# Transformer block: differential attention, routed experts, Fourier and neighbourhood mixing

A Trainium2 kernel in Tile, and a series of changes to it. Each change is traced through the code, then its result is given.

The kernel runs one block over 512 tokens of width 1024. Differential attention over two groups of four heads comes first, and its projections and other side work are interleaved as Python generators through `Fill`. A loop over 16 experts then gathers up to 96 tokens each from `xs_d`, computes gate, up and down products, and stores 96 rows per expert in `y_d`, the last expert's after a `tc.If` that handles experts with more tokens. Indirect gathers fetch those rows into `yg` and `combined` adds them into `XP`, after which a second mixer with context keys, neighbourhood attention and a Fourier branch follows. Most matmuls take fp16 high and low halves made by `hilo`, raw weights pass through six `slot` buffers, PSUM is divided into the tags `mm`, `tp` and `sc`, and Tile orders the engines by the accesses to each tile.

## The inputs

The reference program's inputs, by name, type and shape:

~~~text
x: float32 [1, 512, 1024]
norm_mix: float32 [1, 1024]
norm_ffn: float32 [1, 1024]
da_w_in: float32 [1, 1024, 3072]
da_q_norm: float32 [1, 64]
da_k_norm: float32 [1, 64]
da_lambda_q1: float32 [1, 64]
da_lambda_k1: float32 [1, 64]
da_lambda_q2: float32 [1, 64]
da_lambda_k2: float32 [1, 64]
da_subln: float32 [1, 128]
da_w_out: float32 [1, 1024, 1024]
nsa_w_in: float32 [0, 1024, 1840]
nsa_q_norm: float32 [0, 64]
nsa_k_norm: float32 [0, 3, 64]
nsa_cmp_pos: float32 [0, 2, 32, 64]
nsa_cmp_w1: float32 [0, 2, 2048, 256]
nsa_cmp_w2: float32 [0, 2, 256, 64]
nsa_w_out: float32 [0, 1024, 1024]
gdn_w_in: float32 [0, 1024, 4112]
gdn_conv_w: float32 [0, 4, 3072]
gdn_a_log: float32 [0, 8]
gdn_dt_bias: float32 [0, 8]
gdn_out_norm: float32 [0, 128]
gdn_w_out: float32 [0, 1024, 1024]
lru_w_in: float32 [0, 1024, 2048]
lru_conv_w: float32 [0, 4, 1024]
lru_conv_b: float32 [0, 1024]
lru_w_a: float32 [0, 4, 256, 256]
lru_b_a: float32 [0, 1024]
lru_w_x: float32 [0, 4, 256, 256]
lru_b_x: float32 [0, 1024]
lru_lambda: float32 [0, 1024]
lru_w_out: float32 [0, 1024, 1024]
moe_w_group: float32 [1, 1024, 4]
moe_b_group: float32 [1, 4]
moe_w_router: float32 [1, 1024, 16]
moe_b_router: float32 [1, 16]
moe_w_gate: float32 [1, 16, 1024, 512]
moe_w_up: float32 [1, 16, 1024, 512]
moe_w_down: float32 [1, 16, 512, 1024]
c_2: float32 [1, 1024]
ctx_2: float32 [1, 256, 1024]
c_ctx_2: float32 [1024]
norm_g_2: float32 [1, 1024]
w_ada_2: float32 [1, 1024, 3072]
b_ada_2: float32 [1, 3072]
w_in_2: float32 [1, 1024, 3072]
w_four_2: float32 [1, 512, 512]
q_norm_g_2: float32 [1, 64]
k_norm_g_2: float32 [1, 64]
rel_bias_2: float32 [1, 8, 15, 31]
w_out_2: float32 [1, 1024, 1024]
~~~

## The kernel

This version passes the check below. Parts that the changes do not touch are left out, as marked.

~~~python
import math
from contextlib import ExitStack
import numpy as np
import concourse.bass as bass
import concourse.tile as tile
from concourse import mybir
from concourse._compat import with_exitstack
F16 = mybir.dt.float16
F32 = mybir.dt.float32
I32 = mybir.dt.int32
AF = mybir.ActivationFunctionType
ALU = mybir.AluOpType
AX = mybir.AxisListType
PSUM = bass.MemoryType.PSUM
DRAM = bass.MemoryType.DRAM
P = 128
T = 512
D = 1024
NT = 4
KD = 8
EPS = 1e-6
NEG = -1e30
SW = 256.0
NE = 16
CAP = 96
NHALF = 257
def _table(items):
    t, n = {}, 0
    for name, w in items:
        t[name] = (n, n + w)
        n += w
    return t, n
COLS, NSMALL = _table((("qg", 1), ("kg", 1), ("subln", 1), ("q2g", 1), ("k2g", 1), ("g2", 8), ("cx", 8), ("cc", 8),
                       ("bada", 24), ("lam", 256), ("rb", 20), ("wr", 160), ("gffn", 8)))
CC, NCST = _table((("ident", 128), ("tri", 128), ("iota", CAP), ("tokid", 4), ("g16", NE), ("e96", NE), ("sel", 2),
# ... lines 36 to 39 left out
    def put(name, a):
        c[:, CC[name][0]:CC[name][1]] = np.broadcast_to(np.asarray(a, np.float32), (P, CC[name][1] - CC[name][0]))
# ... lines 42 to 74 left out
def _window(rel):
    q = np.arange(P)
    k = np.arange(256)
    dr = k[None, :] % 8 - q[:, None] % 8 + 7
    dc = np.clip(k[None, :] // 8 - 8 - q[:, None] // 8, -15, 15) + 15
    return rel[:, dr, dc].transpose(1, 0, 2).reshape(P, 8 * 256)
@with_exitstack
def block_kernel(ctx: ExitStack, tc: tile.TileContext, a, out, dbg=None):
    nc = tc.nc
    const = ctx.enter_context(tc.tile_pool(name="const", bufs=1))
    big = ctx.enter_context(tc.tile_pool(name="big", bufs=1))
    wk = ctx.enter_context(tc.tile_pool(name="wk", bufs=1))
    tiny = ctx.enter_context(tc.tile_pool(name="tiny", bufs=3))
    psm = ctx.enter_context(tc.tile_pool(name="psm", bufs=4, space=PSUM))
    pst = ctx.enter_context(tc.tile_pool(name="pst", bufs=2, space=PSUM))
    pss = ctx.enter_context(tc.tile_pool(name="pss", bufs=2, space=PSUM))
    dram = ctx.enter_context(tc.tile_pool(name="dram", bufs=1, space=DRAM))
    def bank(kind, name):
        return {"mm": psm, "tp": pst, "sc": pss}[kind].tile([P, 512], F32, tag=kind, name=name)
    def slot(name):
        return big.tile([P, 4096], F32, tag="slot", bufs=6, name=name)
    def xslot(name):
        return big.tile([P, 4096], F32, tag="x", name=name)
    def w4(name, dt=F32):
        t = wk.tile([P, D], F32, tag="w4", bufs=5, name=name)
        return t if dt == F32 else t.bitcast(dt)
    def w2(name):
        return wk.tile([P, 512], F32, tag="w2", bufs=5, name=name)
    def sqt(name):
        return wk.tile([P, 512], F32, tag="sq", bufs=2, name=name)
    def h15(name):
        return wk.tile([P, 768], F16, tag="h15", bufs=5, name=name)
    def mm(o, lhsT, rhs, start, stop):
        nc.tensor.matmul(o, lhsT=lhsT, rhs=rhs, start=start, stop=stop)
    def mm3(o, lh, ll, rh, rl, first, last):
        mm(o, lh, rh, first, False)
        mm(o, lh, rl, False, False)
        mm(o, ll, rh, False, last)
    def stt(o, in0, sc, in1, op0=ALU.mult, op1=ALU.add):
        nc.vector.scalar_tensor_tensor(o, in0, sc, in1, op0=op0, op1=op1)
    def hilo(h, l, src, scale=1.0):
        nc.scalar.activation(h, src, AF.Copy, scale=scale)
        if isinstance(scale, float) and scale == 1.0:
            nc.vector.tensor_tensor(l, src, h, op=ALU.subtract)
        else:
            stt(l, src, scale, h, op1=ALU.subtract)
    x_in = xslot("x_in").rearrange("p (t d) -> p t d", t=NT)
    cst = const.tile([P, NCST], F32, name="cst")
    gmixB = w4("gmixB")
    sm = const.tile([P, NSMALL], F32, name="sm")
    nc.sync.dma_start(x_in[:, 0, :], a["x"][0:P, :])
    nc.sync.dma_start(gmixB, a["norm_mix"].partition_broadcast(P))
    nc.sync.dma_start(cst, a["cst"])
    for t in range(1, NT):
        nc.sync.dma_start(x_in[:, t, :], a["x"][t * P:(t + 1) * P, :])
    def S(name, i=0, n=1):
        lo = COLS[name][0]
        return sm[:, lo + i:lo + i + n]
    def K(name, i=0, n=None):
        lo, hi = CC[name]
        return cst[:, lo + i:(hi if n is None else lo + i + n)]
    ident = K("ident")
    mhalf = const.tile([P, 8], F32, name="mhalf")
    nc.gpsimd.memset(mhalf, -0.5)
    def load(src, name, width=4096, parts=1, q=None):
        t = slot(name)
        v = t[:, :width].rearrange("p (k n) -> p k n", k=src.shape[1])
        n = src.shape[1] // parts
        for i in range(parts):
            (q or nc.sync).dma_start(v[:, i * n:(i + 1) * n], src[:, i * n:(i + 1) * n])
        return t
    def cols(w, c):
        return w[:, c * 512:(c + 1) * 512].rearrange("(k p) n -> p k n", p=P)
    def rsqrt(ss, n, mult, eps, name):
        u = tiny.tile([P, n], F32, tag=f"rs{n}", name=name + "u")
        nc.vector.tensor_scalar(u, ss, mult, eps, op0=ALU.mult, op1=ALU.add)
        r = tiny.tile([P, n], F32, tag=f"rr{n}", name=name + "r")
        nc.gpsimd.tensor_tensor(r, u, mhalf[:, :n], op=ALU.pow)
        return r
    def row_rstd(src, name):
        ss = tiny.tile([P, 1], F32, tag="ss", name=name + "ss")
        junk = sqt(name + "j").bitcast(F16)
        nc.scalar.activation(junk, src, AF.Square, accum_out=ss)
        return rsqrt(ss, 1, 1.0 / D, EPS, name)
    def transpose_to(o, in_, n=P):
        nc.tensor.transpose(o, in_, ident[:n, :n])
    def flip_rows(src, h, l, t, nm, scale):
        for g in range(2):
            pt = bank("tp", f"{nm}{t}{g}")
            for k in range(4):
                transpose_to(pt[:, k * P:(k + 1) * P], src[:, (g * 4 + k) * P:(g * 4 + k + 1) * P])
            o = (slice(None), slice(g * 4, g * 4 + 4), slice(t * P, (t + 1) * P))
            hilo(h[o], l[o], pt.rearrange("p (k t) -> p k t", k=4), scale)
    class Fill:
        def __init__(self, gen, total):
            self.gen, self.total, self.done, self.live = gen, total, 0, True
        def step(self, n=1):
            for _ in range(n):
                if self.live:
                    try:
                        next(self.gen)
                        self.done += 1
                    except StopIteration:
                        self.live = False
        def upto(self, frac):
            while self.live and self.done < frac * self.total:
                self.step()
        def drain(self):
            while self.live:
                self.step()
    def run_all(*gens):
        for g in gens:
            for _ in g:
                pass
    class Weights:
        def __init__(self, src, name, scale=SW, parts=1, pieces=4, width=4096, dst=None, q=None):
            self.r = load(src, name, width, parts, q)
            self.s = dst
            self.name, self.scale, self.pieces, self.width, self.i = name, scale, pieces, width, 0
        def piece(self, n=1):
            for _ in range(n):
                if self.i == self.pieces:
                    return
                if self.s is None:
                    self.s = big.tile([P, 2, 4096], F16, tag="spl", bufs=2, name=self.name + "s")
                w = self.width // self.pieces
                c = slice(self.i * w, (self.i + 1) * w)
                hilo(self.s[:, 0, c], self.s[:, 1, c], self.r[:, c], self.scale)
                self.i += 1
        @property
        def w(self):
            self.piece(self.pieces)
            v = self.s.rearrange("p v (k n) -> p v k n", n=512)
            return v[:, 0], v[:, 1]
    DQ = 1.0 / (64.0 * SW)
    def heads_norm(ps, o, name, desc):
        sq = sqt(name + "sq")
        nc.scalar.activation(sq, ps, AF.Square)
        ss = tiny.tile([P, 8], F32, tag="ss8", name=name + "ss8")
        nc.vector.reduce_sum(ss, sq.rearrange("p (h d) -> p h d", d=64), axis=AX.X)
        r = rsqrt(ss, 8, 1.0 / 64, EPS / (desc * desc), name)
        nc.vector.tensor_tensor(o.rearrange("p (h d) -> p h d", d=64), ps.rearrange("p (h d) -> p h d", d=64),
                                r[:, :, None].to_broadcast([P, 8, 64]), op=ALU.mult)
    def pairs_T(nats, gain, th, tl, name):
        n = len(nats) * P
        for j in range(4):
            pt = bank("tp", f"{name}p{j}")
            for t, nat in enumerate(nats):
                transpose_to(pt[:, t * P:(t + 1) * P], nat[:, j * P:(j + 1) * P])
            hilo(th[:, j, :n], tl[:, j, :n], pt[:, :n], gain(j))
            yield
    def project(ah, al, t, w, name, kk=range(KD), every=KD):
        ps = bank("mm", name)
        s = slice(t * P, (t + 1) * P)
        for i, k in enumerate(kk):
            mm3(ps, ah[:, k, s], al[:, k, s], w[0][:, k, :], w[1][:, k, :], k == kk[0], k == kk[-1])
            if i % every == every - 1 and k != kk[-1]:
                yield
        return ps
    def proj_heads(ah, al, n, w, gain, th, tl, desc, nm, nxt, every, late):
        nats = []
        for t in range(n):
            if t % 2 == 0:
                pair = w4(f"{nm}nat{t}")
            nat = pair[:, (t % 2) * 512:(t % 2) * 512 + 512]
            ps = yield from project(ah, al, t, w.w, f"{nm}{t}", every=every)
            if t == 0 and late:
                yield from late.pop()
            heads_norm(ps, nat, f"{nm}{t}", desc)
            if nxt:
                nxt.piece(-(-4 // n))
            nats.append(nat)
            yield
        late.append(pairs_T(nats, gain, th, tl, nm))
    def proj_plain(ah, al, n, w, evac, nm, nxt, every, late):
        for t in range(n):
            ps = yield from project(ah, al, t, w.w, f"{nm}{t}", every=every)
            if t == 0 and late:
                yield from late.pop()
            evac(t, ps)
            if nxt:
                nxt.piece(-(-4 // n))
            yield
    hT = slot("hT").bitcast(F16).rearrange("p (v k t) -> p v k t", v=2, k=KD)
    hTh, hTl = hT[:, 0], hT[:, 1]
    W = {}
# ... lines 261 to 272 left out
    lp = const.tile([P, 2], F32, name="lp")
    lj = const.tile([P, 64], F32, name="lj")
# ... lines 275 to 277 left out
    le = const.tile([P, 2], F32, name="le")
    nc.scalar.activation(le, lp, AF.Exp)
    lamv = const.tile([P, 2], F32, name="lamv")
    nc.vector.memset(lamv[:, 0:1], 256.0)
    lt = const.tile([P, 1], F32, name="lt")
    nc.vector.tensor_sub(lt, le[:, 0:1], le[:, 1:2])
    nc.vector.tensor_scalar(lamv[:, 1:2], lt, 0.2, -256.0, op0=ALU.add, op1=ALU.mult)
    gq = const.tile([P, 8], F32, name="gq")
    gk = const.tile([P, 8], F32, name="gk")
# ... lines 287 to 290 left out
    g2 = const.tile([P, 2], F32, name="g2s")
    nc.vector.tensor_scalar_mul(g2, S("q2g", 0, 2), 16.0)
    wog = const.tile([P, 1], F32, name="wog")
    nc.vector.tensor_scalar_mul(wog, S("subln"), 0.8 * SW)
    tri = const.tile([P, P], F16, name="tri")
    nc.vector.tensor_copy(tri, K("tri"))
    ones = const.tile([P, P], F16, name="ones")
    nc.gpsimd.memset(ones, 1.0)
    tokid = const.tile([P, 4], F16, name="tokid")
    nc.vector.tensor_copy(tokid, K("tokid"))
    misc = const.tile([P, 1152], F32, tag="misc", name="misc_a")
    master = misc[:, :512]
    nc.gpsimd.dma_start(master, a["master"])
    wrg = const.tile([P, KD, 20], F32, name="wrg")
# ... lines 305 to 307 left out
    QK = [None, None]
# ... lines 309 to 321 left out
        def evac(t, ps):
            hilo(vh[:, t, :], vl[:, t, :], ps, 1.0 / SW)
        yield from proj_plain(hTh, hTl, NT, W[f"v{hf}"], evac, f"v{hf}", nxt, every, late)
    def qkslot(hf):
        QK[hf] = slot(f"qk{hf}").bitcast(F16).rearrange("p (v j t) -> p v j t", v=4, j=4)
    def attention(hf, fill):
# ... lines 328 to 332 left out
        def scores(h, i):
            n = P * (i + 1)
            nm = f"{hf * 4 + h}{i}"
            pscs = [bank("sc", f"s{nm}{c}") for c in range(2)]
            for step in range(3):
                for c in range(2):
                    r = slice(c * 64, c * 64 + 64)
                    A = (qh, qh, ql)[step]
                    B = (kh, kl, kh)[step]
                    mm(pscs[c][:, :n], A[r, h, i * P:(i + 1) * P], B[r, h, :n], step == 0, step == 2)
            st[h, i] = pscs
        def soft1(h, i):
# ... lines 345 to 348 left out
            sums = tiny.tile([P, 2], F32, tag="sums", name="sums" + nm)
            pex = []
            for c, ps in enumerate(st[h, i]):
                z = w2(f"z{nm}{c}")
                mx = tiny.tile([P, 1], F32, tag="mx", name=f"mx{nm}{c}")
                nc.vector.tensor_tensor_reduce(out=z[:, :n], in0=ps[:, :n], in1=master[:, 384 - P * i:],
                                               scale=1.0, scalar=-3e38, op0=ALU.add, op1=ALU.max, accum_out=mx)
                nmx = tiny.tile([P, 1], F32, tag="nmx", name=f"nmx{nm}{c}")
# ... lines 357 to 360 left out
        def soft2(h, i):
            n = P * (i + 1)
            nm = f"{hf * 4 + h}{i}"
            pex, sums = st[h, i]
            rc = tiny.tile([P, 2], F32, tag="rc", name="rc" + nm)
            nc.vector.reciprocal(rc, sums)
            ra = tiny.tile([P, 2], F32, tag="ra", name="ra" + nm)
            nc.vector.tensor_tensor(ra, rc, lamv, op=ALU.mult)
            nc.vector.tensor_scalar(pex[1][:, :n], pex[1][:, :n], ra[:, 1:2], None, op0=ALU.mult)
            stt(pex[0][:, :n], pex[0][:, :n], ra[:, 0:1], pex[1][:, :n])
            st[h, i] = pex[0]
        def flip(h, i):
            n = P * (i + 1)
            nm = f"{hf * 4 + h}{i}"
            pd = st[h, i]
            pt = bank("tp", "pt" + nm)
            for b in range(i + 1):
                transpose_to(pt[:, b * P:(b + 1) * P], pd[:, b * P:(b + 1) * P])
            pth, ptl = h15("pth" + nm), h15("ptl" + nm)
            hilo(pth[:, :n], ptl[:, :n], pt[:, :n])
            st[h, i] = (pth, ptl)
        def values(h, i):
            if i == 0:
                pos[h] = bank("mm", f"o{hf * 4 + h}")
            pth, ptl = st.pop((h, i))
            hs = slice(h * P, (h + 1) * P)
            for b in range(i + 1):
                bs = slice(b * P, (b + 1) * P)
                mm3(pos[h][:, i * P:(i + 1) * P], pth[:, bs], ptl[:, bs], vh[:, b, hs], vl[:, b, hs], b == 0, b == i)
        def norm_o(h):
            head = hf * 4 + h
            po = pos[h]
            sq = sqt(f"osq{head}")
            nc.scalar.activation(sq, po, AF.Square)
            ss = tiny.tile([P, 4], F32, tag="oss", name=f"oss{head}")
            nc.vector.reduce_sum(ss, sq.rearrange("p (h d) -> p h d", d=P), axis=AX.X)
            r = rsqrt(ss, 4, 65536.0 / (128.0 * 16384.0 ** 2), EPS * 65536.0, f"or{head}")
            pos[h] = (po, r)
        def scale_o(h):
            head = hf * 4 + h
            po, r = pos[h]
            on = w2(f"on{head}")
            nc.vector.tensor_tensor(on.rearrange("p (h d) -> p h d", d=P), po.rearrange("p (h d) -> p h d", d=P),
                                    r[:, :, None].to_broadcast([P, 4, P]), op=ALU.mult)
            pos[h] = on
        def flip_o(h):
            head = hf * 4 + h
            on = pos.pop(h)
            pt = bank("tp", f"ot{head}")
            for i in range(NT):
                transpose_to(pt[:, i * P:(i + 1) * P], on[:, i * P:(i + 1) * P])
            hilo(oTh[:, head, :].rearrange("p (c r) -> p c r", r=8), oTl[:, head, :].rearrange("p (c r) -> p c r", r=8),
                 pt.rearrange("p (r c) -> p c r", r=8))
        n = len(steps)
        for s in range(n + 4):
# ... lines 416 to 420 left out
            if 1 <= s <= n:
                flip(*steps[s - 1])
            if s >= 2 and (s - 2) % 4 == 3 and s - 2 < n:
                norm_o(steps[s - 2][0])
            fill.upto((s + 0.8) / (n + 1))
            if s < n:
                soft2(*steps[s])
            if s >= 3 and (s - 3) % 4 == 3 and s - 3 < n:
                scale_o(steps[s - 3][0])
            if 1 <= s <= n:
                values(*steps[s - 1])
            if s >= 4 and (s - 4) % 4 == 3 and s - 4 < n:
                flip_o(steps[s - 4][0])
        fill.drain()
    qkslot(0)
    run_all(proj_qkv(0, KD, W.get("q1")))
    qkslot(1)
    oT = slot("oT").bitcast(F16).rearrange("p (v k t) -> p v k t", v=2, k=KD)
    oTh, oTl = oT[:, 0], oT[:, 1]
    W["q1"].piece(4)
    attention(0, Fill(proj_qkv(1, 2, None), 56))
    csil = const.tile([P, KD, 32], F32, name="csil")
    nc.gpsimd.memset(csil, 0.0)
    for v, nm in enumerate(("cx", "cc")):
        nc.scalar.activation(csil[:, :, v], S(nm, 0, 8), AF.Silu)
    mod = const.tile([P, 24, 2], F32, name="mod")
    aff = const.tile([P, 2, KD], F32, name="aff")
    def modulation(n):
        r = load(cols(a["w_ada"], n), f"ada{n}").rearrange("p (k n) -> p k n", k=KD)
        yield
        ps = bank("mm", f"adap{n}")
        for k in range(KD):
            j = k % 4
            mm(ps[32 * j:32 * j + 32, :], csil[:, k, :], r[:, k, :], k < 4, k >= 4)
        yield
        ar = sqt(f"ar{n}")
        nc.scalar.activation(ar, ps, AF.Copy)
        yield
        mp = bank("mm", f"modp{n}")
        for q in range(4):
            mm(mp[:, q * 2:q * 2 + 2], ar[:, q * P:(q + 1) * P], K("sel"), True, True)
        nc.vector.tensor_tensor(mod[:, n * 4:n * 4 + 4, :], mp[:, :8].rearrange("p (n v) -> p n v", v=2),
                                S("bada", n * 4, 4)[:, :, None].to_broadcast([P, 4, 2]), op=ALU.add)
        yield
    D2 = 1.0 / (16.0 * SW)
    ws = []
    XP = slot("XP").rearrange("p (t d) -> p t d", t=NT)
    cnT = const.tile([P, 4096], F16, tag="late", name="cnT")
    cnh, cnl = (cnT[:, i * 2048:(i + 1) * 2048].rearrange("p (k t) -> p k t", k=KD) for i in range(2))
    def out_rows(t, c, half):
        ps = bank("mm", f"y{half}{t}{c}")
        s = slice(t * P, (t + 1) * P)
        cs = slice(c * 512, (c + 1) * 512)
        wh, wl = (v.rearrange("p (k c) n -> p k c n", c=2) for v in ws[half].w)
        for k in range(4):
            mm3(ps, oTh[:, half * 4 + k, s], oTl[:, half * 4 + k, s], wh[:, k, c, :], wl[:, k, c, :], k == 0, k == 3)
            if half == 0 and k == 1:
                yield
        stt(XP[:, t, cs], ps, 1.0 / (64.0 * SW), XP[:, t, cs])
        yield
    def context_rows():
        for v in range(2):
            stt(aff[:, v, :], mod[:, 8:16, v], 1.0, S("g2", 0, 8), op0=ALU.add, op1=ALU.mult)
        crow = [w4(f"ctx{t}") for t in range(2)]
        for t in range(2):
            nc.sync.dma_start(crow[t], a["ctx"][t * P:(t + 1) * P, :])
        yield
        for t in range(2):
            r = row_rstd(crow[t], f"cn{t}")
            nc.vector.tensor_scalar(crow[t], crow[t], r, None, op0=ALU.mult)
            yield
        for k in range(KD):
            pt = bank("tp", f"cnp{k}")
            for t in range(2):
                transpose_to(pt[:, t * P:(t + 1) * P], crow[t][:, k * P:(k + 1) * P])
            u = sqt(f"cnu{k}")[:, :256]
            nc.vector.tensor_scalar(u, pt[:, :256], aff[:, 1, k:k + 1], mod[:, k, 1:2], op0=ALU.mult, op1=ALU.add)
            hilo(cnh[:, k, :], cnl[:, k, :], u, 16.0)
            yield
    def spread(col, o, nm):
        for c in range(2):
            ps = bank("mm", f"{nm}{c}")
            for q in range(4):
                mm(ps[:, q * P:(q + 1) * P], col(c * 4 + q).to_broadcast([P, P]), ident, True, True)
            nc.scalar.activation(o[:, c * 512:(c + 1) * 512], ps, AF.Copy)
            yield
    def wout(i):
        return Weights(a["da_w_out"][i * 512:(i + 1) * 512].rearrange("(k p) n -> p k n", p=P), f"wo{i}", wog)
    EW = []
    def eload():
        n = len(EW)
        if n < 3 * NE:
            e, j = divmod(n, 3)
            nm = ("w_gate", "w_up", "w_down")[j]
            EW.append(Weights(a[nm][e].rearrange("(k p) n -> p k n", p=P), f"{nm}{e}", dst=sdown if j == 2 else None))
    ada_order = (2, 3, 0, 1, 4, 5)
    def behind():
        ada = [modulation(n) for n in ada_order]
        for g in ada[:2]:
            next(g)
        xp = a["x"].rearrange("(r c) d -> c r d", r=8)
        for t in range(NT):
            nc.sync.dma_start(XP[:, t, :], xp[16 * t:16 * t + 16])
        for i in range(8):
            if i + 2 < 6:
                next(ada[i + 2])
            if i < 6:
                next(ada[i])
            yield from out_rows(i // 2, i % 2, 0)
            if i < 6:
                yield from ada[i]
            if i == 5:
                ws.append(wout(1))
        yield from context_rows()
        ws[1].piece(4)
    ws.append(wout(0))
    ws[0].piece(4)
    attention(1, Fill(behind(), 50))
    sdown = xslot("sdown").bitcast(F16).rearrange("p (v n) -> p v n", v=2)
    gainB = w4("gainB")
    nc.gpsimd.dma_start(gainB, a["norm_ffn"].partition_broadcast(P))
    xs_d = dram.tile([T, D], F32, name="xs_d")
    y_d = dram.tile([NE * CAP, D], F32, name="y_d")
    lgp = bank("sc", "lgp")
    xTs = {}
    rs = {}
    def scaled_rows(t):
        r = row_rstd(XP[:, t, :], f"m{t}")
        rs[t] = r
        xs = w4(f"xs{t}")
        stt(xs, XP[:, t, :], r, gainB, op1=ALU.mult)
        nc.gpsimd.dma_start(xs_d[t * P:(t + 1) * P, :], xs)
    def flip_x(t, g):
        if g == 0:
            xTs[t] = w4(f"xT{t}").rearrange("p (k t) -> p k t", k=KD)
        pt = bank("tp", f"xTp{t}{g}")
        for k in range(4):
            transpose_to(pt[:, k * P:(k + 1) * P], XP[:, t, (g * 4 + k) * P:(g * 4 + k + 1) * P])
        o, i = xTs[t][:, g * 4:g * 4 + 4, :], pt.rearrange("p (k t) -> p k t", k=4)
        if g == 0:
            nc.scalar.activation(o, i, AF.Copy)
        else:
            nc.vector.tensor_copy(o, i)
    def logits(t):
        for k in range(KD):
            mm(lgp[:, t * 20:(t + 1) * 20], xTs[t][:, k, :], wrg[:, k, :], k == 0, k == KD - 1)
    for _ in range(3):
        eload()
    for t in range(NT):
        run_all(out_rows(t, 0, 1))
        if t > 0:
            flip_x(t - 1, 1)
            scaled_rows(t - 1)
        run_all(out_rows(t, 1, 1))
        flip_x(t, 0)
        if t > 0:
            logits(t - 1)
        EW[0].piece(1)
    flip_x(3, 1)
    logits(3)
    scaled_rows(3)
    if dbg == "x1":
        for t in range(NT):
            nc.sync.dma_start(out[t * P:(t + 1) * P, :], XP[:, t, :])
        return
    for _ in range(2):
        eload()
    mk = const.tile([P, 1152], F32, tag="misc", name="misc_m")
    off = [0]
    def t3(shape, dt=F32):
        n = int(np.prod(shape))
        v = mk[:, off[0]:off[0] + n]
        off[0] += n
        if dt != F32:
            v = v.bitcast(dt)[:, :n]
        if len(shape) > 1:
            names = "abcd"[:len(shape)]
            v = v.rearrange(f"p ({' '.join(names)}) -> p {' '.join(names)}", **{c: s for c, s in zip(names, shape)})
        return v
    lg = t3([4, 20])
    for t in range(NT):
        stt(lg[:, t, :], lgp[:, t * 20:(t + 1) * 20], rs[t], S("rb", 0, 20))
    def first_max(v, n, oh):
        m = t3([4])
        nc.vector.reduce_max(m, v, axis=AX.X)
        nc.vector.tensor_tensor(oh, v, m[:, :, None].to_broadcast([P, 4, n]), op=ALU.is_ge)
        stt(oh, oh, -64.0, K("g16", 0, n)[:, None, :].to_broadcast([P, 4, n]))
        i = t3([4])
        nc.vector.tensor_reduce(i, oh, axis=AX.X, op=ALU.min)
        nc.vector.tensor_tensor(oh, oh, i[:, :, None].to_broadcast([P, 4, n]), op=ALU.is_equal)
        return m, oh
# ... lines 612 to 617 left out
    OH = t3([2, 4, NE])
# ... lines 619 to 638 left out
    def slots_of(e0, e1):
        for e in range(e0, e1):
            se = h15(f"se{e}")[:, :4 * CAP].rearrange("p (t c) -> p t c", t=4)
            nc.vector.tensor_tensor(se, rkm[:, :, e:e + 1].to_broadcast([P, 4, CAP]),
                                    K("iota")[:, None, :].to_broadcast([P, 4, CAP]), op=ALU.is_equal)
            for t in range(NT):
                mm(pi[:CAP, e:e + 1], se[:, t, :], tokid[:, t:t + 1], t == 0, t == NT - 1)
        nc.vector.tensor_copy(ix[:CAP, e0:e1], pi[:CAP, e0:e1])
    DG = 1.0 / (64.0 * SW)
    HS = 16.0
    W4 = 4 * CAP
    xgs, ht, psg = {}, {}, {}
    def gather(e):
        xg = w4(f"xg{e}")
        nc.gpsimd.indirect_dma_start(out=xg[:CAP, :], out_offset=None, in_=xs_d[:, :],
                                     in_offset=bass.IndirectOffsetOnAxis(ap=ix[:CAP, e:e + 1], axis=0))
        xgs[e] = xg
    def flip_tokens(e):
        xg = xgs[e]
        h, l = h15(f"xgh{e}"), h15(f"xgl{e}")
        for g in range(2):
            pt = bank("tp", f"xgp{e}{g}")
            for k in range(4):
                transpose_to(pt[:, k * CAP:(k + 1) * CAP], xg[:CAP, (g * 4 + k) * P:(g * 4 + k + 1) * P], CAP)
            hilo(h[:, g * W4:(g + 1) * W4], l[:, g * W4:(g + 1) * W4], pt[:, :W4], 64.0)
        xgs[e] = [v.rearrange("p (k t) -> p k t", k=KD) for v in (h, l)]
    def hidden(e, j, nxt):
        wh, wl = EW[3 * e + j].w
        h, l = xgs[e]
        ps = bank("mm", f"gu{j}_{e}")
        for m in range(4):
            ms = slice(m * P, (m + 1) * P)
            o = ps[:, m * CAP:(m + 1) * CAP]
            for k in range(KD):
                mm(o, wh[:, k, ms], h[:, k, :], k == 0, False)
                mm(o, wh[:, k, ms], l[:, k, :], False, False)
                mm(o, wl[:, k, ms], h[:, k, :], False, k == KD - 1)
            if nxt:
                nxt.piece()
        psg[e, j] = ps
    def silu(e):
        sg = w2(f"sg{e}")
        nc.scalar.activation(sg[:, :W4], psg[e, 0][:, :W4], AF.Silu, scale=DG)
        ht[e] = sg
    def gated(e):
        sg = ht[e]
        stt(sg[:, :W4], psg[e, 1][:, :W4], DG * HS, sg[:, :W4], op1=ALU.mult)
        hx = h15(f"hx{e}")
        hilo(hx[:, :W4], hx[:, W4:], sg[:, :W4])
        ht[e] = hx
    def down(e, nxt):
        hh, hl = ht[e][:, :W4], ht[e][:, W4:]
        wh, wl = (v.rearrange("p (f c) n -> p f c n", c=2) for v in EW[3 * e + 2].w)
        y = w4(f"y{e}")
        for c in range(2):
            ps = bank("sc", f"yp{e}{c}")
            for f in range(4):
                fs = slice(f * CAP, (f + 1) * CAP)
                mm3(ps[:CAP, :], hh[:, fs], hl[:, fs], wh[:, f, c, :], wl[:, f, c, :], f == 0, f == 3)
            if nxt:
                nxt.piece(2)
            cs = slice(c * 512, (c + 1) * 512)
            if c == 0:
                nc.scalar.activation(y[:CAP, cs], ps[:CAP, :], AF.Copy, scale=1.0 / (HS * SW))
            else:
                nc.vector.tensor_scalar(y[:CAP, cs], ps[:CAP, :], 1.0 / (HS * SW), None, op0=ALU.mult)
        nc.gpsimd.dma_start(y_d[e * CAP:(e + 1) * CAP, :], y[:CAP, :])
    slots_of(0, 1)
    gather(0)
    slots_of(1, 2)
    gather(1)
    EW[0].piece(4)
    slots_of(2, NE)
    ex = t3([4, 4])
# ... lines 713 to 736 left out
    posi = t3([2, 4], I32)
    stt(posi, rsel, CAP - 1.0, esel, op0=ALU.min)
    wmain = t3([2, 4])
    stt(wmain, rsel, float(CAP), wt, op0=ALU.is_lt, op1=ALU.mult)
    flip_tokens(0)
    for e in range(NE):
# ... lines 743 to 747 left out
        if e + 1 < NE:
            flip_tokens(e + 1)
        else:
            W["k"] = Weights(cols(a["w_in"], 3), "bk")
            W["v"] = Weights(cols(a["w_in"], 4), "bv")
        nxt = EW[3 * e + 3] if e + 1 < NE else None
        if e > 0:
            down(e - 1, nxt)
        else:
            nxt.piece(4)
        eload()
        hidden(e, 1, EW[3 * e + 2])
        eload()
        if e + 1 < NE:
            gated(e)
    most = nc.values_load(flag[0:1, 0:1], min_val=0, max_val=2 * T)
    with tc.If(most > CAP):
        rj, w16, tmp = t3([4, NE]), t3([4, NE]), t3([4, NE])
        nc.vector.tensor_copy(rj, rkm)
        for j in range(2):
            nc.vector.tensor_tensor(w16 if j == 0 else tmp, OH[:, j], wt[:, j, :, None].to_broadcast([P, 4, NE]), op=ALU.mult)
        nc.vector.tensor_tensor(w16, w16, tmp, op=ALU.add)
        y2_d = dram.tile([CAP, D], F32, name="y2_d")
        rr, rw, ri, xix = t3([4]), t3([4]), t3([4], I32), t3([1], I32)
        with tc.For_i(1, (T + CAP - 1) // CAP, 1):
            nc.vector.tensor_scalar(rj, rj, -float(CAP), None, op0=ALU.add)
            with tc.For_i(0, NE, 1) as e:
                se = h15("xse")[:, :W4].rearrange("p (t c) -> p t c", t=4)
                nc.vector.tensor_tensor(se, rj[:, :, 0:1].to_broadcast([P, 4, CAP]),
                                        K("iota")[:, None, :].to_broadcast([P, 4, CAP]), op=ALU.is_equal)
                pi = bank("sc", "xpi")
                for t in range(NT):
                    mm(pi[:CAP, 0:1], se[:, t, :], tokid[:, t:t + 1], t == 0, t == NT - 1)
# ... lines 781 to 791 left out
                for j, nm in enumerate(("w_gate", "w_up")):
                    r = slot("x" + nm).rearrange("p (k n) -> p k n", k=KD)
                    nc.sync.dma_start(r, a[nm][bass.ds(e, 1)].rearrange("o (k p) n -> p (o k) n", p=P))
                    ps = bank("mm", f"xgu{j}")
                    for m in range(4):
# ... lines 797 to 801 left out
                nc.vector.tensor_tensor(sg[:, :W4], pgu[1][:, :W4], sg[:, :W4], op=ALU.mult)
                r = slot("xw_down").rearrange("p (k n) -> p k n", k=4)
                nc.sync.dma_start(r, a["w_down"][bass.ds(e, 1)].rearrange("o (k p) n -> p (o k) n", p=P))
                y = w4("xy")
                for c in range(2):
                    ps = bank("sc", f"xyp{c}")
                    cs = slice(c * 512, (c + 1) * 512)
                    for f in range(4):
                        mm(ps[:CAP, :], sg[:, f * CAP:(f + 1) * CAP], r[:, f, cs], f == 0, f == 3)
                    nc.vector.tensor_copy(y[:CAP, cs], ps[:CAP, :])
                nc.sync.dma_start(y2_d[:, :], y[:CAP, :])
                nc.vector.tensor_scalar(rr, rj[:, :, 0], 4096.0, None, op0=ALU.add)
                nc.vector.tensor_scalar(ri, rr, 0.0, CAP - 1.0, op0=ALU.max, op1=ALU.min)
                stt(rw, rr, 0.0, w16[:, :, 0], op0=ALU.is_ge, op1=ALU.mult)
                stt(rw, rr, float(CAP), rw, op0=ALU.is_lt, op1=ALU.mult)
                for t in range(NT):
                    yg = w4(f"xyg{t}")
                    nc.gpsimd.indirect_dma_start(out=yg[:, :], out_offset=None, in_=y2_d[:, :],
                                                 in_offset=bass.IndirectOffsetOnAxis(ap=ri[:, t:t + 1], axis=0))
                    stt(XP[:, t, :], yg, rw[:, t:t + 1], XP[:, t, :])
                for v in (rj, w16):
                    nc.vector.tensor_copy(tmp, v)
                    nc.vector.tensor_copy(v[:, :, :NE - 1], tmp[:, :, 1:])
                    nc.vector.tensor_copy(v[:, :, NE - 1:], tmp[:, :, :1])
    yg = [slot(f"yg{i}").rearrange("p (t d) -> p t d", t=NT) for i in range(2)]
    def fetch(t):
        for j in range(2):
            nc.gpsimd.indirect_dma_start(out=yg[j][:, t, :], out_offset=None, in_=y_d[:, :],
                                         in_offset=bass.IndirectOffsetOnAxis(ap=posi[:, j, t:t + 1], axis=0))
    def combined(t):
        for j in range(2):
            stt(XP[:, t, :], yg[j][:, t, :], wmain[:, j, t:t + 1], XP[:, t, :])
    if dbg == "x2":
        gated(NE - 1)
        down(NE - 1, None)
        for t in range(NT):
            fetch(t)
            combined(t)
            nc.sync.dma_start(out[t * P:(t + 1) * P, :], XP[:, t, :])
        return
    kvc = slot("kvc")
    kvc16 = kvc[:, :2048].bitcast(F16)
    kch, kcl = (kvc16[:, i * 1024:(i + 1) * 1024].rearrange("p (j t) -> p j t", j=4) for i in range(2))
    vch, vcl = (kvc16[:, 2048 + i * 1024:2048 + (i + 1) * 1024].rearrange("p (t n) -> p t n", t=2) for i in range(2))
    AB = [w4(f"AB{i}") for i in range(2)]
    xnT = slot("xnT").bitcast(F16).rearrange("p (v k t) -> p v k t", v=2, k=KD)
    xh, xl = xnT[:, 0], xnT[:, 1]
    xr = {}
    rr = {}
    def row_scale(t):
        rr[t] = row_rstd(XP[:, t, :], f"xn{t}")
    def row_affine(t):
        x = w4(f"xr{t}")
        stt(x, XP[:, t, :], rr[t], AB[0], op1=ALU.mult)
        nc.gpsimd.tensor_tensor(x, x, AB[1], op=ALU.add)
        xr[t] = x
    def row_flip(t):
        flip_rows(xr[t], xh, xl, t, "xnp", 16.0)
    def evac_vc(t, ps):
        hilo(vch[:, t, :], vcl[:, t, :], ps, 1.0 / SW)
    late = []
    with tc.manual_schedule():
        gated(NE - 1)
        W["k"].piece(1)
        down(NE - 1, W["k"])
        W["k"].piece(1)
        for t in range(NT):
            fetch(t)
        run_all(spread(lambda k: aff[:, 0, k:k + 1], AB[0], "aB"), spread(lambda k: mod[:, k, 0:1], AB[1], "bB"))
        kp = proj_heads(cnh, cnl, 2, W["k"], lambda j: g2[:, 1:2], kch, kcl, D2, "kc", W["v"], KD, late)
        next(kp)
        combined(0)
        row_scale(0)
        next(kp)
        run_all(kp)
        combined(1)
        row_scale(1)
        row_affine(0)
        pv = proj_plain(cnh, cnl, 2, W["v"], evac_vc, "vc", None, KD, [])
        next(pv)
        combined(2)
        row_scale(2)
        row_affine(1)
        row_flip(0)
        combined(3)
        row_scale(3)
        W["q"] = Weights(cols(a["w_in"], 2), "bq", q=nc.scalar)
        row_affine(2)
        row_flip(1)
        run_all(late.pop())
        run_all(pv)
        row_affine(3)
        row_flip(2)
        row_flip(3)
    maskb = const.tile([P, 1152], F32, tag="misc", name="misc_b")
    mask = maskb[:, :768]
    nc.gpsimd.dma_start(mask, a["mask"])
    lc = const.tile([P, 2048], F32, tag="late", name="late_b")
    qkx = slot("qkx").bitcast(F16).rearrange("p (v j t) -> p v j t", v=4, j=4)
    qxh, qxl, kxh, kxl = (qkx[:, i] for i in range(4))
    run_all(proj_heads(xh, xl, NT, W["k"], lambda j: g2[:, 1:2], kxh, kxl, D2, "kx", None, KD, late))
    W["ng"] = Weights(cols(a["w_in"], 5), "ngw")
    ngv = slot("ngv")
    ng = ngv[:, :2048].rearrange("p (t n) -> p t n", t=NT)
    vx16 = ngv[:, 2048:].bitcast(F16).rearrange("p (v t n) -> p v t n", v=2, t=NT)
    vxh, vxl = vx16[:, 0], vx16[:, 1]
    VT = [[(0, 448, 64), (64, 0, 64)]] + [[(0, 64 + 128 * i, 128)] for i in range(3)]
    for b in range(4):
        ps = bank("mm", f"vx{b}")
        vw = W["v"].w
        for k in range(KD):
            for o, s0, n in VT[b]:
                s = slice(s0, s0 + n)
                mm3(ps[o:o + n, :], xh[:, k, s], xl[:, k, s], vw[0][:, k, :], vw[1][:, k, :], k == 0, k == KD - 1)
        if b == 0:
            run_all(late.pop())
        hilo(vxh[:, b, :], vxl[:, b, :], ps, 1.0 / SW)
        W["q"].piece()
    W["f"] = Weights(cols(a["w_in"], 0), "bf")
    run_all(proj_heads(xh, xl, NT, W["q"], lambda j: g2[:, 0:1], qxh, qxl, D2, "qx", W["ng"], KD, late))
    for t in range(NT):
        s = slice(t * P, (t + 1) * P)
        ps = bank("mm", f"ng{t}")
        gw = W["ng"].w
        for k in range(KD):
            mm3(ps, xh[:, k, s], xl[:, k, s], gw[0][:, k, :], gw[1][:, k, :], k == 0, k == KD - 1)
        if t == 0:
            run_all(late.pop())
        W["f"].piece()
        nc.scalar.activation(ng[:, t, :], ps, AF.Silu, scale=D2)
    cT = xslot("cT").bitcast(F16).rearrange("p (v k t) -> p v k t", v=2, k=KD)
    cTh, cTl = cT[:, 0], cT[:, 1]
    dfg = lc[:, 1536:1792].bitcast(F16).rearrange("p (v n) -> p v n", v=2)
    yT = kvc[:, 2048:].bitcast(F16).rearrange("p (v g t) -> p v g t", v=2, g=4)
    SC = 1.0 / 65536.0
    def fourier():
# ... lines 938 to 940 left out
        abh, abl = (w4(f"ab{i}", F16).rearrange("p (s g c) -> p s g c", s=2, g=4) for i in range(2))
        cr = load(a["dft"].rearrange("p (s n) -> p s n", s=2), "dftr", 1026)
        fw = W["f"].w
        fold, nyps = {}, {}
# ... lines 945 to 986 left out
        cw = big.tile([P, 2, 4096], F16, tag="spl", bufs=2, name="dfts")
# ... lines 988 to 991 left out
        nys = const.tile([1, 257], F16, name="nys")
# ... lines 993 to 1042 left out
    ISC = 1.0 / 2048.0
    KEYS = [[(0, 448, 64), (64, 0, 192)], [(0, 64, 256)], [(0, 192, 256)], [(0, 320, 192), (192, 0, 64)]]
    VB = [[0, 1], [1, 2], [2, 3], [3, 0]]
# ... lines 1046 to 1050 left out
    def neighbours(fill):
        steps = [(j, t) for j in range(4) for t in range(NT)]
        st, pos = {}, {}
        def scores(j, t):
            pscs = [bank("sc", f"ns{t}{j}{c}") for c in range(2)]
            for (o, s0, n), (bh, bl) in [(x, (kxh, kxl)) for x in KEYS[t]] + [((256, 0, 256), (kch, kcl))]:
                for step in range(3):
                    for c in range(2):
                        r = slice(c * 64, c * 64 + 64)
                        A = (qxh, qxh, qxl)[step]
                        B = (bh, bl, bh)[step]
                        mm(pscs[c][:, o:o + n], A[r, j, t * P:(t + 1) * P], B[r, j, s0:s0 + n], step == 0, step == 2)
            st[j, t] = pscs
        def soft(j, t):
            if t == 0:
# ... lines 1066 to 1069 left out
                pos[j, "s"] = tiny.tile([P, 8], F32, tag="nsum", name=f"nsum{j}")
            sums = pos[j, "s"]
            zs = []
            for c in range(2):
# ... lines 1074 to 1079 left out
                mx = tiny.tile([P, 1], F32, tag="mx", name="mx" + nm)
                nc.vector.tensor_tensor_reduce(out=z, in0=st[j, t][c], in1=m, scale=1.0, scalar=-3e38, op0=ALU.add,
                                               op1=ALU.max, accum_out=mx)
                nmx = tiny.tile([P, 1], F32, tag="nmx", name="nmx" + nm)
# ... lines 1084 to 1110 left out
        def gated_o(j):
            rc = tiny.tile([P, 8], F32, tag="nrc", name=f"nrc{j}")
            nc.vector.reciprocal(rc, pos[j, "s"])
            nc.vector.tensor_scalar(rc, rc, 1.0 / 4096.0, None, op0=ALU.mult)
            on = sqt(f"non{j}")
            nc.vector.tensor_tensor(on.rearrange("p (h d) -> p h d", d=64), pos[j].rearrange("p (h d) -> p h d", d=64),
                                    rc[:, :, None].to_broadcast([P, 8, 64]), op=ALU.mult)
            nc.vector.tensor_tensor(on.rearrange("p (t d) -> p t d", t=4), on.rearrange("p (t d) -> p t d", t=4),
                                    ng[:, :, j * P:(j + 1) * P], op=ALU.mult)
            pos[j] = on
        def flip_o(j):
            pt = bank("tp", f"nT{j}")
            for t in range(NT):
                transpose_to(pt[:, t * P:(t + 1) * P], pos[j][:, t * P:(t + 1) * P])
            hilo(cTh[:, 4 + j, :], cTl[:, 4 + j, :], pt, 4.0)
# ... lines 1126 to 1144 left out
    gxc = const.tile([P, KD], F32, name="gxc")
# ... lines 1146 to 1161 left out
def host_arrays(i):
# ... lines 1163 to 1165 left out
    parts = {
        "qg": np.tile(f("da_q_norm")[0], 2)[:, None],
        "kg": np.tile(f("da_k_norm")[0], 2)[:, None],
        "subln": f("da_subln")[0][:, None],
        "q2g": np.tile(f("q_norm_g_2")[0], 2)[:, None],
        "k2g": np.tile(f("k_norm_g_2")[0], 2)[:, None],
# ... lines 1172 to 1187 left out
def kernel(**inputs):
# ... lines 1189 to 1193 left out
    for n, v in arrays.items():
        aps[n[3:]] = nc.dram_tensor(n, v.shape, mybir.dt.from_np(v.dtype), kind="ExternalInput").ap()
    out = nc.dram_tensor("out", (T, D), F32, kind="ExternalOutput").ap()
# ... lines 1197 to 1201 left out
~~~

## The check

Each version is built for the chip and then run in the instruction-level simulator with its race detector on. The run must end, and the outputs must be finite and agree with the reference within bounds. A version can fail by a data race (a PSUM bank conflict among them), a semaphore race, a deadlock, NaN or inf, wrong values, a read of memory that it has not written, or a refusal by the build. The simulator fills memory that was never written with NaN and refuses most reads of bytes that still belong to an earlier tile. Tile gives a tile its slot at its first write; tiles of one tag take their slots in the order in which the code first writes them, while other ready work may be reordered; a deadlock over slots is found when the kernel is built.

## Change 1, to the kernel above

~~~diff
--- before.py
+++ after.py
@@ -758,8 +758,9 @@
         eload()
         hidden(e, 1, EW[3 * e + 2])
         eload()
-        if e + 1 < NE:
-            gated(e)
+        gated(e)
+    W["k"].piece(2)
+    down(NE - 1, W["k"])
     most = nc.values_load(flag[0:1, 0:1], min_val=0, max_val=2 * T)
     with tc.If(most > CAP):
         rj, w16, tmp = t3([4, NE]), t3([4, NE]), t3([4, NE])
~~~

The change runs `gated(NE - 1)`, two pieces of `W["k"]` and `down(NE - 1, W["k"])` ahead of the `tc.If`, and leaves the `tc.manual_schedule()` block as printed. Two things are to be checked: whether `ht[NE - 1]` holds the output of `silu` at every call of `gated(NE - 1)`, and whether the `spl` slot taken by `W["k"]` is free when its first piece is written.

`gated(e)` takes `sg = ht[e]`, overwrites `sg[:, :W4]` with `psg[e, 1]` times `DG * HS` times `sg`, splits that into a new fp16 tile `hx`, and ends with `ht[e] = hx`. The loop now does this at e = 15, and the `tc.manual_schedule()` block still begins with `gated(NE - 1)`. At that second call `ht[15]` is the fp16 `hx`, not the fp32 tile from `silu`.

With s the silu value and u the up projection, the first call leaves 16·s·u in the high half. The second multiplies by 16·u again and stores 256·s·u² in fp16. Where s·u² passes 256, the value exceeds 65504 and becomes inf; `hilo` then subtracts inf from inf. Smaller elements carry an extra factor 16·u, and the second `down` stores them over rows 1440 to 1535 of `y_d`.

The `spl` tag has two slots, first written in the order `EW[45]`, `EW[46]`, `W["k"]`. `EW[45].s` feeds only `psg[15, 0]`, which `silu` consumes before `gated(15)`, so that slot is free.

Verdict: it produces NaN or inf.

Result: the version produced NaN or inf.

~~~text
NonfiniteError: hx15_7885 has 105 nonfinite elements, 0.213623046875%
~~~

## Change 2, to the kernel above

~~~diff
--- before.py
+++ after.py
@@ -136,12 +136,12 @@
     ident = K("ident")
     mhalf = const.tile([P, 8], F32, name="mhalf")
     nc.gpsimd.memset(mhalf, -0.5)
-    def load(src, name, width=4096, parts=1, q=None):
-        t = slot(name)
+    def load(src, name, width=4096, parts=1, into=None):
+        t = slot(name) if into is None else into(name)
         v = t[:, :width].rearrange("p (k n) -> p k n", k=src.shape[1])
         n = src.shape[1] // parts
         for i in range(parts):
-            (q or nc.sync).dma_start(v[:, i * n:(i + 1) * n], src[:, i * n:(i + 1) * n])
+            nc.sync.dma_start(v[:, i * n:(i + 1) * n], src[:, i * n:(i + 1) * n])
         return t
     def cols(w, c):
         return w[:, c * 512:(c + 1) * 512].rearrange("(k p) n -> p k n", p=P)
@@ -187,8 +187,8 @@
             for _ in g:
                 pass
     class Weights:
-        def __init__(self, src, name, scale=SW, parts=1, pieces=4, width=4096, dst=None, q=None):
-            self.r = load(src, name, width, parts, q)
+        def __init__(self, src, name, scale=SW, parts=1, pieces=4, width=4096, dst=None):
+            self.r = load(src, name, width, parts)
             self.s = dst
             self.name, self.scale, self.pieces, self.width, self.i = name, scale, pieces, width, 0
         def piece(self, n=1):
@@ -758,8 +758,9 @@
         eload()
         hidden(e, 1, EW[3 * e + 2])
         eload()
-        if e + 1 < NE:
-            gated(e)
+        gated(e)
+    W["k"].piece(2)
+    down(NE - 1, W["k"])
     most = nc.values_load(flag[0:1, 0:1], min_val=0, max_val=2 * T)
     with tc.If(most > CAP):
         rj, w16, tmp = t3([4, NE]), t3([4, NE]), t3([4, NE])
@@ -824,7 +825,7 @@
                     nc.vector.tensor_copy(v[:, :, :NE - 1], tmp[:, :, 1:])
                     nc.vector.tensor_copy(v[:, :, NE - 1:], tmp[:, :, :1])
     yg = [slot(f"yg{i}").rearrange("p (t d) -> p t d", t=NT) for i in range(2)]
-    def fetch(t):
+    for t in range(NT):
         for j in range(2):
             nc.gpsimd.indirect_dma_start(out=yg[j][:, t, :], out_offset=None, in_=y_d[:, :],
                                          in_offset=bass.IndirectOffsetOnAxis(ap=posi[:, j, t:t + 1], axis=0))
@@ -832,10 +833,7 @@
         for j in range(2):
             stt(XP[:, t, :], yg[j][:, t, :], wmain[:, j, t:t + 1], XP[:, t, :])
     if dbg == "x2":
-        gated(NE - 1)
-        down(NE - 1, None)
         for t in range(NT):
-            fetch(t)
             combined(t)
             nc.sync.dma_start(out[t * P:(t + 1) * P, :], XP[:, t, :])
         return
@@ -847,52 +845,35 @@
     xnT = slot("xnT").bitcast(F16).rearrange("p (v k t) -> p v k t", v=2, k=KD)
     xh, xl = xnT[:, 0], xnT[:, 1]
     xr = {}
-    rr = {}
-    def row_scale(t):
-        rr[t] = row_rstd(XP[:, t, :], f"xn{t}")
-    def row_affine(t):
+    def normed_rows(t):
+        r = row_rstd(XP[:, t, :], f"xn{t}")
         x = w4(f"xr{t}")
-        stt(x, XP[:, t, :], rr[t], AB[0], op1=ALU.mult)
+        nc.scalar.activation(x, XP[:, t, :], AF.Copy, scale=r)
+        nc.vector.tensor_tensor(x, x, AB[0], op=ALU.mult)
         nc.gpsimd.tensor_tensor(x, x, AB[1], op=ALU.add)
         xr[t] = x
-    def row_flip(t):
-        flip_rows(xr[t], xh, xl, t, "xnp", 16.0)
+    def rows():
+        for t in range(NT):
+            combined(t)
+            normed_rows(t)
+            yield
+            if t > 0:
+                flip_rows(xr[t - 1], xh, xl, t - 1, "xnp", 16.0)
+            yield
+        flip_rows(xr[NT - 1], xh, xl, NT - 1, "xnp", 16.0)
     def evac_vc(t, ps):
         hilo(vch[:, t, :], vcl[:, t, :], ps, 1.0 / SW)
+    W["q"] = Weights(cols(a["w_in"], 2), "bq")
     late = []
-    with tc.manual_schedule():
-        gated(NE - 1)
-        W["k"].piece(1)
-        down(NE - 1, W["k"])
-        W["k"].piece(1)
-        for t in range(NT):
-            fetch(t)
-        run_all(spread(lambda k: aff[:, 0, k:k + 1], AB[0], "aB"), spread(lambda k: mod[:, k, 0:1], AB[1], "bB"))
-        kp = proj_heads(cnh, cnl, 2, W["k"], lambda j: g2[:, 1:2], kch, kcl, D2, "kc", W["v"], KD, late)
-        next(kp)
-        combined(0)
-        row_scale(0)
-        next(kp)
-        run_all(kp)
-        combined(1)
-        row_scale(1)
-        row_affine(0)
-        pv = proj_plain(cnh, cnl, 2, W["v"], evac_vc, "vc", None, KD, [])
-        next(pv)
-        combined(2)
-        row_scale(2)
-        row_affine(1)
-        row_flip(0)
-        combined(3)
-        row_scale(3)
-        W["q"] = Weights(cols(a["w_in"], 2), "bq", q=nc.scalar)
-        row_affine(2)
-        row_flip(1)
-        run_all(late.pop())
-        run_all(pv)
-        row_affine(3)
-        row_flip(2)
-        row_flip(3)
+    run_all(spread(lambda k: aff[:, 0, k:k + 1], AB[0], "aB"), spread(lambda k: mod[:, k, 0:1], AB[1], "bB"))
+    run_all(proj_heads(cnh, cnl, 2, W["k"], lambda j: g2[:, 1:2], kch, kcl, D2, "kc", W["v"], KD, late))
+    R = rows()
+    next(R)
+    next(R)
+    for _ in proj_plain(cnh, cnl, 2, W["v"], evac_vc, "vc", None, KD, late):
+        for _ in range(2):
+            next(R, None)
+    run_all(R)
     maskb = const.tile([P, 1152], F32, tag="misc", name="misc_b")
     mask = maskb[:, :768]
     nc.gpsimd.dma_start(mask, a["mask"])
~~~

The change finishes the last expert before the `tc.If`, replaces the manual schedule with a `rows()` generator interleaved with `proj_plain`, and swaps `load`'s `q` argument for `into`. Two things are to be checked: whether the six `slot` buffers come free in the first-write order of `W["q"].r`, `kvc` and `xnT`, and whether the five `w4` buffers suffice for `AB`, the `kc` pair and `xr`.

`W["k"].piece(2)` and the first `nxt.piece(2)` call in `down` finish all four pieces before the `tc.If`, so `W["k"].r` has no later reader. `XP`, `W["v"].r`, the two `yg` tiles and `W["q"].r` then hold five `slot` buffers. `kvc` is first written by the first step of `pairs_T` inside `proj_plain`, and takes the sixth. `xnT` is first written just after, by `flip_rows(xr[0], ...)`. By then `proj_heads` has called `nxt.piece(2)` in both trips, so `W["v"].r` is fully split and its buffer goes to `xnT`.

The `w4` order is `AB[0]`, `AB[1]`, the single `kc` pair, `xr0`, `xr1`: five buffers. In `rows()`, `xr[0]` is flipped before `xr2` is written, and `xr[1]` before `xr3`, so each takes a released buffer without waiting for the pair or `AB`.

`down(NE - 1, W["k"])` also precedes the gathers, so all 16 × 96 = 1536 rows of `y_d` are written before they are read.

Verdict: it passes the check.

Result: the version passed the check.

## Change 3, to the kernel above

~~~diff
--- before.py
+++ after.py
@@ -468,7 +468,7 @@
     cnT = const.tile([P, 4096], F16, tag="late", name="cnT")
     cnh, cnl = (cnT[:, i * 2048:(i + 1) * 2048].rearrange("p (k t) -> p k t", k=KD) for i in range(2))
     def out_rows(t, c, half):
-        ps = bank("mm", f"y{half}{t}{c}")
+        ps = bank("sc" if half and c else "mm", f"y{half}{t}{c}")
         s = slice(t * P, (t + 1) * P)
         cs = slice(c * 512, (c + 1) * 512)
         wh, wl = (v.rearrange("p (k c) n -> p k c n", c=2) for v in ws[half].w)
@@ -513,29 +513,32 @@
             e, j = divmod(n, 3)
             nm = ("w_gate", "w_up", "w_down")[j]
             EW.append(Weights(a[nm][e].rearrange("(k p) n -> p k n", p=P), f"{nm}{e}", dst=sdown if j == 2 else None))
-    ada_order = (2, 3, 0, 1, 4, 5)
     def behind():
-        ada = [modulation(n) for n in ada_order]
-        for g in ada[:2]:
-            next(g)
+        ada = {n: modulation(n) for n in range(6)}
+        order = (2, 3, 0, 1, 4, 5)
+        for n in order[:2]:
+            next(ada[n])
         xp = a["x"].rearrange("(r c) d -> c r d", r=8)
         for t in range(NT):
             nc.sync.dma_start(XP[:, t, :], xp[16 * t:16 * t + 16])
+        cr = context_rows()
         for i in range(8):
-            if i + 2 < 6:
-                next(ada[i + 2])
             if i < 6:
-                next(ada[i])
-            yield from out_rows(i // 2, i % 2, 0)
-            if i < 6:
-                yield from ada[i]
+                if i + 2 < 6:
+                    next(ada[order[i + 2]])
+                yield from ada[order[i]]
             if i == 5:
                 ws.append(wout(1))
-        yield from context_rows()
-        ws[1].piece(4)
+            yield from out_rows(i // 2, i % 2, 0)
+            if i >= 4:
+                for _ in range(3):
+                    if next(cr, 1) is None:
+                        yield
+            if i >= 6:
+                ws[1].piece(2)
     ws.append(wout(0))
     ws[0].piece(4)
-    attention(1, Fill(behind(), 50))
+    attention(1, Fill(behind(), 44))
     sdown = xslot("sdown").bitcast(F16).rearrange("p (v n) -> p v n", v=2)
     gainB = w4("gainB")
     nc.gpsimd.dma_start(gainB, a["norm_ffn"].partition_broadcast(P))
~~~

The change puts half of the second-half `out_rows` results in `sc` banks and reorders `behind()` so that each modulation precedes its `out_rows` and `context_rows` is interleaved from `i >= 4`. Two things are to be checked: whether the `mod` columns that `context_rows` reads are written before its steps reach them, and whether `lgp` and the `out_rows` banks fit the two `sc` slots in first-write order.

`modulation(n)` writes columns `n * 4` to `n * 4 + 3` of `mod`. The first step of `context_rows` reads `mod[:, 8:16, v]`, from n = 2 and 3; its last eight steps read `mod[:, k, 1:2]`, from n = 0 and 1. With `order = (2, 3, 0, 1, 4, 5)`, `yield from ada[order[i]]` completes those four in trips 0 to 3, and `cr` is first stepped in trip 4. Trips 4 to 7 call `next(cr, 1)` twelve times; the generator has 1 + 2 + 8 = 11 yields, so the twelfth call ends it and nothing is left undone.

`lgp` takes its slot at its first write, `logits(0)` in trip t = 1. The `sc` order is therefore `y101`, `y111`, `lgp`, `y121`, `y131`. Each `y` bank is released by the `stt` into `XP` that closes its `out_rows`. `lgp` takes a slot that a finished `y` bank has released and keeps it; `y121` and then `y131` use the other slot. By the Trainium skill's page "PSUM — Partial Sum Buffer", a starting matmul clears written-bits only in its own bank, so these groups leave `lgp` intact.

Verdict: it passes the check.

Result: the version passed the check.

## Change 4, on top of change 2

~~~diff
--- before.py
+++ after.py
@@ -758,9 +758,8 @@
         eload()
         hidden(e, 1, EW[3 * e + 2])
         eload()
-        gated(e)
-    W["k"].piece(2)
-    down(NE - 1, W["k"])
+        if e + 1 < NE:
+            gated(e)
     most = nc.values_load(flag[0:1, 0:1], min_val=0, max_val=2 * T)
     with tc.If(most > CAP):
         rj, w16, tmp = t3([4, NE]), t3([4, NE]), t3([4, NE])
~~~

The change restores the `e + 1 < NE` condition on `gated(e)` in the expert loop and deletes the `W["k"].piece(2)` and `down(NE - 1, W["k"])` that followed the loop. Two things are to be checked: whether every row of `y_d` that the `yg` gathers can read has been written, and whether all four pieces of `W["k"]` are split before `proj_heads` reads them.

`y_d` has `NE * CAP` = 1536 rows, and `down(e, ...)` writes rows `e * CAP` to `e * CAP + 95`. The only call left on the executed path is `down(e - 1, nxt)` under `if e > 0`, with e from 1 to 15. It covers experts 0 to 14, rows 0 to 1439. The version it starts from has no later `gated(NE - 1)` or `down(NE - 1, ...)`, so rows 1440 to 1535 are never written.

The eight gathers into `yg` each fetch 128 rows at `posi`, which is `esel` plus `rsel` capped at 95. The 512 tokens make 1024 choices over 16 experts, 64 per expert on average, and a token sent to expert 15 addresses those last 96 rows. The simulator has NaN there in place of the expert's output.

`W["k"]` is intact: `proj_heads` passes `w.w`, and that property calls `self.piece(self.pieces)`, which splits all four pieces before the first matmul. The gathers nevertheless read unwritten rows.

Verdict: it produces NaN or inf.

Result: the version produced NaN or inf.

~~~text
NonfiniteError: y_d_3006 has 11264 nan elements, 8.59375% of the runs that the gather moves
~~~
